# A change to a kernel

A Trainium2 kernel in Tile. Each change is traced through the code before it is run; then its result is given, and at the end why.

## The reference

~~~python
import numpy as np
def setup_inputs():
    batch, seq, dim = 16, 1024, 512
    return {
        "x": np.random.randn(batch, seq, dim).astype(np.float32),
    }
def reference(x: np.ndarray) -> np.ndarray:
    temp = 0.5
    x_scaled = x / temp
    x_max = np.max(x_scaled, axis=-1, keepdims=True)
    exp_x = np.exp(x_scaled - x_max)
    return (exp_x / np.sum(exp_x, axis=-1, keepdims=True)).astype(np.float32)
import numpy as _np_drawn
_drawn = setup_inputs
def setup_inputs():
    _np_drawn.random.seed(32153532)
    return _drawn()
~~~

## The kernel

This version passes the check below.

~~~python
from contextlib import ExitStack
import concourse.bass as bass
import concourse.tile as tile
from concourse import bass_utils, mybir
from concourse._compat import with_exitstack
@with_exitstack
def kernel_body(
    ctx: ExitStack,
    tc: tile.TileContext,
    x: bass.AP,
    out: bass.AP,
):
    nc = tc.nc
    fp32 = mybir.dt.float32
    P = nc.NUM_PARTITIONS
    AX = mybir.AxisListType.X
    EXP = mybir.ActivationFunctionType.Exp
    COPY = mybir.ActivationFunctionType.Copy
    MAX = mybir.AluOpType.max
    D = x.shape[-1]
    xf = x.flatten_outer_dims()
    of = out.flatten_outer_dims()
    N = xf.shape[0]
    G = 16
    C = N // (P * G)
    assert C * P * G == N
    xr = xf.rearrange("(c p g) d -> c p g d", p=P, g=G)
    outr = of.rearrange("(c p g) d -> c p g d", p=P, g=G)
    WHOLE = [(0, G)]
    LOADS = [[(0, 4), (4, G)]] + [WHOLE] * 7
    BLOCKS = [[(0, 4), (4, 8), (8, G)]] + [WHOLE] * 6 + [[(0, 8), (8, G)]]
    STORES = [[(0, 8), (8, G)]] + [WHOLE] * 7
    BMAX = 16
    BUFS = 6
    data = ctx.enter_context(tc.tile_pool(name="data", bufs=BUFS))
    stats = ctx.enter_context(tc.tile_pool(name="stats", bufs=6))
    ctx.enter_context(tc.manual_schedule())
    warm = stats.tile([P, 1], fp32, name="warm", bufs=1)
    nc.vector.memset(warm, 0.0)
    nc.scalar.activation(out=warm, in_=warm, func=EXP)
    chunks = {}
    blocks = [(c, lo, hi) for c in range(C) for lo, hi in BLOCKS[c]]
    n = len(blocks)
    biases, sums, recips = {}, {}, {}
    def load(c):
        if c < BUFS:
            chunks[c] = data.tile([P, G, D], fp32, name="xt")
        else:
            chunks[c] = chunks[c - BUFS]
        xt = chunks[c]
        for lo, hi in LOADS[c]:
            nc.sync.dma_start(out=xt[:, lo:hi, :], in_=xr[c][:, lo:hi, :])
    def shift(i):
        c, lo, hi = blocks[i]
        if c not in chunks:
            load(c)
        b = hi - lo
        negmax = stats.tile([P, BMAX], fp32, name="negmax")
        nc.vector.tensor_reduce(
            negmax[:, 0:b], chunks[c][:, lo:hi, :], axis=AX, op=MAX, negate=True
        )
        biases[i] = stats.tile([P, BMAX], fp32, name="bias")
        nc.vector.tensor_scalar_mul(biases[i][:, 0:b], negmax[:, 0:b], 2.0)
    def exponentials(i):
        c, lo, hi = blocks[i]
        sums[i] = stats.tile([P, BMAX], fp32, name="sums")
        for g in range(hi - lo):
            row = chunks[c][:, lo + g, :]
            nc.scalar.activation(
                out=row,
                in_=row,
                func=EXP,
                bias=biases[i][:, g : g + 1],
                scale=2.0,
                accum_out=sums[i][:, g : g + 1],
            )
    def scale_vector(i):
        c, lo, hi = blocks[i]
        b = hi - lo
        k = b - b // 8
        recips[i] = stats.tile([P, BMAX], fp32, name="recip")
        nc.vector.reciprocal(recips[i][:, 0:b], sums[i][:, 0:b])
        rows = chunks[c][:, lo : lo + k, :]
        nc.vector.tensor_mul(
            rows, rows, recips[i][:, 0:k].unsqueeze(2).broadcast_to((P, k, D))
        )
    def scale_scalar(i):
        c, lo, hi = blocks[i]
        b = hi - lo
        for g in range(b - b // 8, b):
            row = chunks[c][:, lo + g, :]
            nc.scalar.activation(
                out=row, in_=row, func=COPY, scale=recips[i][:, g : g + 1]
            )
    def store(i):
        c, _, end = blocks[i]
        if end < G:
            return
        for lo, hi in STORES[c]:
            nc.scalar.dma_start(
                out=outr[c][:, lo:hi, :], in_=chunks[c][:, lo:hi, :]
            )
    shift(0)
    shift(1)
    exponentials(0)
    for i in range(n):
        if i + 1 < n:
            exponentials(i + 1)
        scale_vector(i)
        scale_scalar(i)
        if i + 2 < n:
            shift(i + 2)
        store(i)
_INS = ['x']
_OUTS = [((16, 1024, 512), 'float32')]
def kernel(**inputs):
    import numpy as _np
    import concourse.bacc as _bacc
    import concourse.tile as _tile
    from concourse import mybir as _mybir
    from concourse.bass_utils import run_bass_kernel_spmd as _run
    nc = _bacc.Bacc("TRN2", target_bir_lowering=False, num_devices=1)
    arrays, args = {}, []
    for name in _INS:
        a = _np.ascontiguousarray(inputs[name])
        if a.dtype.kind in "iu":
            a = a.astype(_np.int64)
        arrays[f"in_{name}_dram"] = a
        args.append(nc.dram_tensor(f"in_{name}_dram", a.shape, _mybir.dt.from_np(a.dtype), kind="ExternalInput").ap())
    for i, (shape, dtype) in enumerate(_OUTS):
        dt = _mybir.dt.from_np(_np.dtype(dtype))
        args.append(nc.dram_tensor(f"out_{i}_dram", shape, dt, kind="ExternalOutput").ap())
    with _tile.TileContext(nc) as tc:
        kernel_body(tc, *args)
    r = _run(nc, [arrays], core_ids=[0])
    got = tuple(r.results[0][f"out_{i}_dram"] for i in range(len(_OUTS)))
    return got[0]
~~~

## The check

Each version is built for the chip and then run in the instruction-level simulator with its race detector on. The run must end, and the outputs must be finite and agree with the reference within bounds. A version can fail by a data race, a semaphore race, a deadlock, NaN or inf, wrong values, a read of memory that it has not written, or a refusal by the build. The simulator fills memory that was never written with NaN and refuses most reads of bytes that still belong to an earlier tile. Tile gives a tile its slot at its first write; tiles of one tag take their slots in the order in which the code first writes them, while other ready work may be reordered; a deadlock over slots is found when the kernel is built. The race detector takes semaphore waits and drains, with what follows from them, as order. Queue order serves between TensorE's matmuls and transposes, except in the row-tile case below; on another engine it does not order a compute instruction's write after an earlier compute instruction's read, whatever the distance. It also counts as data races, when nothing orders them, two engines on one PSUM bank and 32-partition quadrant, reads included; two matmuls from different row tiles of one tiling mode into one bank and quadrant; and two Pool instructions in which different Q7 cores both read or both write the same 16 partitions, the cores being counted from each operand's start partition. A wait on an engine's compute instruction covers its earlier compute instructions. Most reads of SBUF or PSUM bytes last written under another tensor's name are refused, padding included.

## Change 1, to the kernel above

~~~diff
--- before.py
+++ after.py
@@ -24,82 +24,114 @@
     G = 16
     C = N // (P * G)
     assert C * P * G == N
+    BUFS = 6
     xr = xf.rearrange("(c p g) d -> c p g d", p=P, g=G)
     outr = of.rearrange("(c p g) d -> c p g d", p=P, g=G)
     WHOLE = [(0, G)]
-    LOADS = [[(0, 4), (4, G)]] + [WHOLE] * 7
-    BLOCKS = [[(0, 4), (4, 8), (8, G)]] + [WHOLE] * 6 + [[(0, 8), (8, G)]]
-    STORES = [[(0, 8), (8, G)]] + [WHOLE] * 7
-    BMAX = 16
-    BUFS = 6
-    data = ctx.enter_context(tc.tile_pool(name="data", bufs=BUFS))
-    stats = ctx.enter_context(tc.tile_pool(name="stats", bufs=6))
-    ctx.enter_context(tc.manual_schedule())
-    warm = stats.tile([P, 1], fp32, name="warm", bufs=1)
-    nc.vector.memset(warm, 0.0)
-    nc.scalar.activation(out=warm, in_=warm, func=EXP)
-    chunks = {}
+    LOADS = [[(0, 4), (4, G)]] + [WHOLE] * (C - 1)
+    BLOCKS = [[(0, 4), (4, 8), (8, G)]] + [WHOLE] * (C - 2) + [[(0, 8), (8, G)]]
     blocks = [(c, lo, hi) for c in range(C) for lo, hi in BLOCKS[c]]
     n = len(blocks)
-    biases, sums, recips = {}, {}, {}
+    pool = ctx.enter_context(tc.tile_pool(name="data", bufs=1))
+    data = pool.tile([P, BUFS, G, D], fp32, name="xt")
+    negmax = pool.tile([P, C, G], fp32, name="negmax")
+    bias = pool.tile([P, C, G], fp32, name="bias")
+    sums = pool.tile([P, C, G], fp32, name="sums")
+    recip = pool.tile([P, C, G], fp32, name="recip")
+    warm = pool.tile([P, 1], fp32, name="warm")
+    ctx.enter_context(tc.tile_critical(no_gpsimd_drain=True))
+    ctx.enter_context(nc.cleanup_on_exit())
+    vector_done = nc.alloc_semaphore("vector_done")
+    scalar_done = nc.alloc_semaphore("scalar_done")
+    vectors, scalars = [0], [0]
+    def vector(instruction):
+        instruction.then_inc(vector_done, 1)
+        vectors[0] += 1
+        return vectors[0]
+    def scalar(instruction, times=1):
+        instruction.then_inc(scalar_done, 1)
+        scalars[0] += times
+        return scalars[0]
+    def rows(c, lo, hi):
+        return data[:, c % BUFS, lo:hi, :]
+    loaded, stored = {}, {}
     def load(c):
-        if c < BUFS:
-            chunks[c] = data.tile([P, G, D], fp32, name="xt")
-        else:
-            chunks[c] = chunks[c - BUFS]
-        xt = chunks[c]
         for lo, hi in LOADS[c]:
-            nc.sync.dma_start(out=xt[:, lo:hi, :], in_=xr[c][:, lo:hi, :])
+            loaded[c, hi] = nc.alloc_semaphore(f"loaded_{c}_{hi}")
+            nc.sync.dma_start(out=rows(c, lo, hi), in_=xr[c][:, lo:hi, :]).then_inc(
+                loaded[c, hi], 16
+            )
+    for c in range(C):
+        stored[c] = nc.alloc_semaphore(f"stored_{c}")
+        if c >= BUFS:
+            nc.sync.wait_ge(stored[c - BUFS], 16)
+        load(c)
+    warmed = vector(nc.vector.memset(warm, 0.0))
+    nc.scalar.wait_ge(vector_done, warmed)
+    scalar(nc.scalar.activation(out=warm, in_=warm, func=EXP))
+    shifted, summed, inverted, scaled = {}, {}, {}, {}
+    arrived = set()
     def shift(i):
         c, lo, hi = blocks[i]
-        if c not in chunks:
-            load(c)
-        b = hi - lo
-        negmax = stats.tile([P, BMAX], fp32, name="negmax")
-        nc.vector.tensor_reduce(
-            negmax[:, 0:b], chunks[c][:, lo:hi, :], axis=AX, op=MAX, negate=True
+        for end in (e for k, e in list(loaded) if k == c):
+            if end >= hi or (c, end) in arrived:
+                break
+        if (c, end) not in arrived:
+            nc.vector.wait_ge(loaded[c, end], 16)
+            arrived.add((c, end))
+        done = vector(
+            nc.vector.tensor_reduce(
+                negmax[:, c, lo:hi], rows(c, lo, hi), axis=AX, op=MAX, negate=True
+            )
         )
-        biases[i] = stats.tile([P, BMAX], fp32, name="bias")
-        nc.vector.tensor_scalar_mul(biases[i][:, 0:b], negmax[:, 0:b], 2.0)
+        nc.vector.wait_ge(vector_done, done)
+        shifted[i] = vector(
+            nc.vector.tensor_scalar_mul(bias[:, c, lo:hi], negmax[:, c, lo:hi], 2.0)
+        )
+    def exponential(c, g, row):
+        return nc.scalar.activation(
+            out=row,
+            in_=row,
+            func=EXP,
+            bias=bias[:, c, g],
+            scale=2.0,
+            accum_out=sums[:, c, g],
+        )
     def exponentials(i):
         c, lo, hi = blocks[i]
-        sums[i] = stats.tile([P, BMAX], fp32, name="sums")
-        for g in range(hi - lo):
-            row = chunks[c][:, lo + g, :]
-            nc.scalar.activation(
-                out=row,
-                in_=row,
-                func=EXP,
-                bias=biases[i][:, g : g + 1],
-                scale=2.0,
-                accum_out=sums[i][:, g : g + 1],
-            )
+        nc.scalar.wait_ge(vector_done, shifted[i])
+        with nc.scalar.Fori(lo, hi) as g:
+            g = bass.ds(g, 1)
+            row = data[:, c % BUFS, g, :]
+            summed[i] = scalar(exponential(c, g, row), hi - lo)
     def scale_vector(i):
         c, lo, hi = blocks[i]
-        b = hi - lo
-        k = b - b // 8
-        recips[i] = stats.tile([P, BMAX], fp32, name="recip")
-        nc.vector.reciprocal(recips[i][:, 0:b], sums[i][:, 0:b])
-        rows = chunks[c][:, lo : lo + k, :]
-        nc.vector.tensor_mul(
-            rows, rows, recips[i][:, 0:k].unsqueeze(2).broadcast_to((P, k, D))
-        )
+        k = hi - lo - (hi - lo) // 8
+        nc.vector.wait_ge(scalar_done, summed[i])
+        inverted[i] = vector(nc.vector.reciprocal(recip[:, c, lo:hi], sums[:, c, lo:hi]))
+        nc.vector.wait_ge(vector_done, inverted[i])
+        part = rows(c, lo, lo + k)
+        factor = recip[:, c, lo : lo + k].unsqueeze(2).broadcast_to((P, k, D))
+        scaled[i] = vector(nc.vector.tensor_mul(part, part, factor))
     def scale_scalar(i):
         c, lo, hi = blocks[i]
-        b = hi - lo
-        for g in range(b - b // 8, b):
-            row = chunks[c][:, lo + g, :]
-            nc.scalar.activation(
-                out=row, in_=row, func=COPY, scale=recips[i][:, g : g + 1]
+        if hi - lo < 8:
+            return
+        nc.scalar.wait_ge(vector_done, inverted[i])
+        for g in range(hi - (hi - lo) // 8, hi):
+            row = data[:, c % BUFS, g, :]
+            scalar(
+                nc.scalar.activation(
+                    out=row, in_=row, func=COPY, scale=recip[:, c, g : g + 1]
+                )
             )
     def store(i):
-        c, _, end = blocks[i]
-        if end < G:
+        c, lo, hi = blocks[i]
+        if hi < G:
             return
-        for lo, hi in STORES[c]:
-            nc.scalar.dma_start(
-                out=outr[c][:, lo:hi, :], in_=chunks[c][:, lo:hi, :]
-            )
+        nc.scalar.wait_ge(vector_done, scaled[i])
+        nc.scalar.wait_ge(scalar_done, scalars[0])
+        nc.scalar.dma_start(out=outr[c], in_=rows(c, 0, G)).then_inc(stored[c], 16)
     shift(0)
     shift(1)
     exponentials(0)
@@ -111,6 +143,9 @@
         if i + 2 < n:
             shift(i + 2)
         store(i)
+    for c in range(BUFS - 4, C):
+        nc.sync.wait_ge(stored[c], 16)
+    nc.all_engine_barrier(sem_only=True)
 _INS = ['x']
 _OUTS = [((16, 1024, 512), 'float32')]
 def kernel(**inputs):
~~~

### Trace

1. The hunks, in order.
 - `BUFS = 6` moves up. `STORES` and `BMAX` go. `LOADS` and `BLOCKS` are written with `C`.
 - The rotating tiles of two pools become one bufs=1 pool: `data` [P,6,16,512], `negmax`, `bias`, `sums` and `recip` [P,8,16], and `warm` [P,1].
 - `manual_schedule` gives way to `tile_critical` with hand-made semaphores `vector_done`, `scalar_done`, `loaded_c_hi` and `stored_c`.
 - All loads are issued up front on sync, with a wait on `stored[c - BUFS]` for c >= 6.
 - `shift` gains the `arrived` logic and two kinds of wait. `exponentials` becomes a `Fori` on the scalar engine. `scale_vector`, `scale_scalar` and `store` gain waits, and each chunk is stored by one DMA.
 - The tail waits on `stored[2]` to `stored[7]`, then a barrier. No PSUM is touched.

2. Constants. N = 16384 and P*G = 2048, so C = 8. `[WHOLE] * (C - 1)` is 7 and `(C - 2)` is 6, the same lists as before. n = 3 + 6 + 2 = 11 blocks. Block 0 is (0,0,4), block 1 is (0,4,8), block 2 is (0,8,16), blocks 3 to 8 are chunks 1 to 6, and blocks 9 and 10 are (7,0,8) and (7,8,16).

3. Space per partition. `data` is 6*16*512*4 = 196608 bytes, the four statistics are 4*512 = 2048 bytes, and `warm` takes a small padded slot. That is about 194 KiB against roughly 208 KiB usable, so it fits.

4. Load side. Sync issues chunk 0 as rows 0:4 with `loaded[0,4]` and rows 4:16 with `loaded[0,16]`, then chunks 1 to 5 with `loaded[c,16]`. It then executes `nc.sync.wait_ge(stored[c - BUFS], 16)` for c = 6 (on `stored[0]`) and c = 7 (on `stored[1]`). Each semaphore belongs to one DMA, and each wait on one is at 16, the full count. The Trainium skill's page on DMA says that only the full 16 means that all data landed, and that completion is not FIFO per issuing engine.

5. Does each vector read wait for its load? The dictionary order of `loaded` is (0,4), (0,16), (1,16), and so on to (7,16), all present before the first `shift`. For `shift(0)`, c=0 and hi=4: the first `end` is 4, `end >= hi` holds, and the loop breaks. (0,4) is not in `arrived`, so `nc.vector.wait_ge(loaded[0,4], 16)` is emitted and (0,4) is added. Rows 0:4 are covered.

6. `shift(1)`, c=0, lo=4, hi=8. The first `end` is again 4. `end >= hi` is 4 >= 8, false. The second half, `(c, end) in arrived`, is (0,4) in {(0,4)}, true. The loop breaks with `end` = 4. Then `if (c, end) not in arrived` is false, so no wait is emitted. The next instruction is `tensor_reduce(negmax[:, 0, 4:8], rows(0, 4, 8))`, whose bytes are written by the DMA that signals `loaded[0,16]`. Is that semaphore awaited elsewhere before this read?

7. `shift(2)`, c=0, hi=16: `end` = 4, 4 >= 16 is false, and (0,4) is in `arrived`, so it breaks with no wait as well. No other line waits on a `loaded` semaphore, so `loaded_0_16` is never awaited anywhere. The vector engine has only the wait on `loaded[0,4]` in front of it. Being behind the first DMA on the same queue gives nothing here, by step 4.

8. Can another path order it? Sync waits on nothing before chunk 6, and nothing that vector has waited for before `shift(1)` depends on the second DMA. The vector waits up to there are `loaded[0,4]` and its own `vector_done` at 2. The scalar engine's `exponentials(1)` waits only for `vector_done` at `shifted[1]`, so it rewrites rows 4:8 in place, also unordered against the load. The second DMA moves 12*2048*128 bytes = 3 MiB against 1 MiB for the first, so it should still be in flight when `shift(1)` runs right after `shift(0)`.

9. The other chunks. Chunks 1 to 6 have one key (c,16): `end` 16 >= 16, a wait is emitted. For block 9, (7,0,8), 16 >= 8 breaks and waits; block 10 finds (7,16) in `arrived`, and the wait already made covers all 16 rows. Only chunk 0 with its two loads is hit.

10. Counts on `vector_done`: warm 1, shift(0) 2 and 3, shift(1) 4 and 5, reciprocal and multiply of block 0 at 6 and 7, shift(2) 8 and 9, block 1 at 10 and 11. The same-engine read of `negmax` waits on `done`, and that of `recip` on `inverted[i]`. These agree with program order.

11. Counts on `scalar_done`: warm 1. The `Fori` body holds one increment and runs hi - lo times, and `scalar(..., hi - lo)` adds the same number: 5 after block 0, 9 after block 1, 17 after block 2, then 33 after block 3, where `exponentials(3)` precedes `scale_scalar(2)`, which makes 34. `summed[i]` is the value after the last trip, so the waits match.

12. Operands of the loop. `bass.ds(g, 1)` gives `bias[:, c, g]` and `sums[:, c, g]` as [P,1] and the row as [P,1,512], with c static. Only the scalar engine uses the register. The printed lines show nothing illegal.

13. In-place sharing. `scale_vector` writes rows lo:lo+k after `summed[i]`. `scale_scalar` writes the remaining row after `inverted[i]`, which itself follows `summed[i]`; for 16 rows k = 14, so rows 0 to 13 and 14 to 15 are disjoint. Closed.

14. Store and reuse. The store of chunk 0 comes at i=2, after `wait_ge(vector_done, scaled[2])` and `wait_ge(scalar_done, scalars[0])`, which is 34. Those cover every compute access of slot 0, and load 6 waits for `stored[0]`. At the tail, `range(2, 8)` covers the stores not already awaited by sync. No second fault here.

15. Weighing. The missing wait on `loaded_0_16` lies on every schedule, at the second block of the first chunk. The read in `shift(1)` and the DMA write of rows 4:16 have no order. The bytes may also be unwritten NaN at that moment, which would make NaN or an unwritten read the symptom, but the DMA has been issued and is in flight, so the unordered pair should be reported first. Forecast: a data race between the load of chunk 0 rows 4:16 and the vector reduction of rows 4:8.

Verdict before the run: it fails with a data race (chance of passing: 3 in 100).

### Result

The version read memory that it had not written, or went out of bounds.

~~~text
RuntimeError: Attempt to read data for sbuf tensor xt_58 (id: 6) accessed memory that's uninitialized
~~~

## Trying a fix

Steps 6 and 7 found this fault: `xt_58` in the message is the `data` tile, named "xt", and rows 4:8 of chunk 0 are read with `loaded_0_16` never awaited. A repair must make `end` the load that covers `hi`.

~~~diff
--- before.py
+++ after.py
@@ -75,5 +75,5 @@
         c, lo, hi = blocks[i]
         for end in (e for k, e in list(loaded) if k == c):
-            if end >= hi or (c, end) in arrived:
+            if end >= hi:
                 break
         if (c, end) not in arrived:
~~~

With the break only at `end >= hi`, `shift(1)` picks end 16 and waits on `loaded[0, 16]` at 16; `shift(2)` and block 10 find their key in `arrived` after a wait that covers their rows. The scalar accesses follow through `shifted`. No increment is added, so the counts stay. The remaining risk is a fault that the early stop hid, in the `Fori` increments or the exit; steps 10 to 14 speak against one. Chance of passing: 90 in 100.

The patched version passed the check.

The run confirms the cause and shows no second fault; the patched version was not run on a chip. The patch cures the fault: `shift(1)` now waits for the load that brings its rows, and that wait also serves `shift(2)`. Rows 4:16 arrive by one DMA, so no needless order is added and nothing of the change is given up. The other chunks have one load each and need no mending.

## Why change 1 failed

By the Trainium skill's DMA page, only the full completion count shows that a load has landed, so a wait on one load says nothing of the next. Before the change Tile generated the waits for the same split load. A chip could be harmed too: stale bytes could enter the maximum, and `exponentials(1)` could rewrite rows under the load.

The trace in hindsight. Steps 6 and 7 found the real cause, and their numbers hold. Step 15 went wrong in the symptom: "the DMA has been issued and is in flight, so the unordered pair should be reported first". A DMA that nothing orders before a read does not protect the read from the check for unwritten memory.

Step 8 had already found that nothing orders the second load before `shift(1)`. Slot 0 of `data` has no earlier writer, so bytes that the load has not yet written are unwritten. That left the unwritten read open, which step 15 weighed and put second. The unordered pair is real, but no run shows a race report for it.

The counts in steps 10, 11 and 14 hold, and the patched version passed with them unchanged.

To carry over. When hand-made waits are skipped through an "already arrived" set, run the selection for every block of a chunk whose load is split, and check that the waits in front of each read cover every row of the block. Testing the last row alone is enough here because each block lies within one load. If the missed load is the first ever write of those bytes and they are still unwritten when they are read, expect the report of an unwritten read.
